# Third-column-group Winograd blocks of the tail: all later weight sums move from the Pool engine to the Vector engine, and the gating multiply moves behind the first bank read

A Trainium2 kernel in raw Bass, reviewed for correctness before it was run.

## The reference

~~~python
import functools
import jax, jax.numpy as jnp
from jax import lax
import numpy as np
D_MODEL = 1024
BATCH = 1
SEQ = 1024
DEPTH = 1
DEC_BATCH = 8
DEC_SEQ = 8
PAST_LEN = 8192
PAGE_SIZE = 128
N_META = 16
H_R = 8
HD_R = 64
C_R = H_R * HD_R
D_W_LORA = 64
D_A_LORA = 64
D_G_LORA = 128
P_R = 3 * C_R + D_W_LORA + D_A_LORA + D_G_LORA
LNX_EPS = 64e-5
H_A = 8
H_KV = 4
HD_A = 64
C_A = H_A * HD_A
C_KV = H_KV * HD_A
H_IDX = 8
D_IDX = 64
TOPK_MAX = 256
P_A = C_A + 2 * C_KV + H_IDX * D_IDX + H_IDX + D_IDX
ROPE_THETA = 500000.0
ROT_FRAC = 4
Q_BLOCK = 128
P_G = 2 * D_MODEL
N_IN = P_R + P_A + P_G
D_FF = ((8 * D_MODEL // 3 + 127) // 128) * 128
CONV_W = 3
RMS_EPS = 1e-6
kernel_name = 'hybrid_rwkv7_dsa_step'
def rms_norm(x, g):
    xf = x.astype(jnp.float32)
    y = xf * lax.rsqrt(jnp.mean(xf * xf, axis=-1, keepdims=True) + RMS_EPS)
    return (y * g.astype(jnp.float32)).astype(x.dtype)
def rope_partial(x, pos):
    d = x.shape[-1]
    rot = d // ROT_FRAC
    half = rot // 2
    inv = ROPE_THETA ** (-jnp.arange(half, dtype=jnp.float32) / half)
    ang = pos.astype(jnp.float32)[:, None] * inv[None, :]
    ang = ang.reshape((1, pos.shape[0]) + (1,) * (x.ndim - 3) + (half,))
    cos, sin = jnp.cos(ang), jnp.sin(ang)
    xf = x.astype(jnp.float32)
    x1, x2, rest = xf[..., :half], xf[..., half:rot], xf[..., rot:]
    out = jnp.concatenate([x1 * cos - x2 * sin, x2 * cos + x1 * sin, rest], axis=-1)
    return out.astype(x.dtype)
def split_cols(p):
    o = 0
    p_r = p[..., o:o + P_R]; o += P_R
    p_a = p[..., o:o + P_A]; o += P_A
    g_r = p[..., o:o + D_MODEL]; o += D_MODEL
    g_a = p[..., o:o + D_MODEL]
    return p_r, p_a, g_r, g_a
def _rwkv7_step(S, inp):
    r, dec, k, v, kk, a = inp
    sa = jnp.einsum('bhvk,bhk->bhv', S, -kk)
    S = S * dec[:, :, None, :] + sa[..., None] * (kk * a)[:, :, None, :] + v[..., None] * k[:, :, None, :]
    y = jnp.einsum('bhvk,bhk->bhv', S, r)
    return S, y
def rwkv7_branch(p_r, shift_prev, s_prev, lp):
    B, T, _ = p_r.shape
    f32 = jnp.float32
    prev = jnp.concatenate([shift_prev[:, None, :].astype(p_r.dtype), p_r[:, :-1]], axis=1)
    pm = p_r + (prev - p_r) * lp['rwkv_mu']
    r = pm[..., :C_R]
    k = pm[..., C_R:2 * C_R]
    v = pm[..., 2 * C_R:3 * C_R]
    o = 3 * C_R
    wd = pm[..., o:o + D_W_LORA]; o += D_W_LORA
    ad = pm[..., o:o + D_A_LORA]; o += D_A_LORA
    gd = pm[..., o:o + D_G_LORA]
    w = -jax.nn.softplus(-(lp['rwkv_w0'] + jnp.tanh(wd) @ lp['rwkv_w_w2'])) - 0.5
    decay = jnp.exp(-jnp.exp(w.astype(f32)))
    a = jax.nn.sigmoid(lp['rwkv_a0'] + ad @ lp['rwkv_w_a2'])
    g = jax.nn.sigmoid(gd) @ lp['rwkv_w_g2']
    heads = lambda t: t.reshape(B, T, H_R, HD_R).astype(f32)
    kk = heads(k * lp['rwkv_k_k'])
    kk = kk * lax.rsqrt(jnp.maximum(jnp.sum(kk * kk, axis=-1, keepdims=True), 1e-24))
    k = k * (1 + (a - 1) * lp['rwkv_k_a'])
    rh, kh, vh, ah, dh = heads(r), heads(k), heads(v), heads(a), heads(decay)
    xs = tuple(jnp.moveaxis(t, 1, 0) for t in (rh, dh, kh, vh, kk, ah))
    s_fin, y = lax.scan(_rwkv7_step, s_prev.astype(f32), xs)
    y = jnp.moveaxis(y, 0, 1)
    mean = jnp.mean(y, axis=-1, keepdims=True)
    var = jnp.mean(jnp.square(y - mean), axis=-1, keepdims=True)
    y = ((y - mean) * lax.rsqrt(var + LNX_EPS)).reshape(B, T, C_R)
    y = y * lp['rwkv_lnx_g'] + lp['rwkv_lnx_b']
    y = y + (jnp.sum(rh * kh * lp['rwkv_r_k'], axis=-1, keepdims=True) * vh).reshape(B, T, C_R)
    out = (y * g.astype(f32)).astype(p_r.dtype)
    return out, s_fin, p_r[:, -1]
def dsa_project(p_a, pos):
    B, T, _ = p_a.shape
    o = 0
    q = p_a[..., o:o + C_A].reshape(B, T, H_A, HD_A); o += C_A
    k = p_a[..., o:o + C_KV].reshape(B, T, H_KV, HD_A); o += C_KV
    v = p_a[..., o:o + C_KV].reshape(B, T, H_KV, HD_A); o += C_KV
    qi = p_a[..., o:o + H_IDX * D_IDX].reshape(B, T, H_IDX, D_IDX); o += H_IDX * D_IDX
    wi = p_a[..., o:o + H_IDX] * (H_IDX ** -0.5); o += H_IDX
    ki = p_a[..., o:o + D_IDX]
    return (rope_partial(q, pos), rope_partial(k, pos), v,
            rope_partial(qi, pos), wi, rope_partial(ki, pos))
def indexer_topk(qi, wi, ki_all, q_pos, n_top):
    sc = jnp.einsum('bqhd,bsd->bqhs', qi, ki_all).astype(jnp.float32) * (D_IDX ** -0.5)
    score = jnp.einsum('bqhs,bqh->bqs', jax.nn.relu(sc), wi.astype(jnp.float32))
    key_pos = jnp.arange(ki_all.shape[1])
    vis = key_pos[None, None, :] <= q_pos[None, :, None]
    score = jnp.where(vis, score, -jnp.inf)
    _, idx = lax.top_k(score, n_top)
    valid = idx <= q_pos[None, :, None]
    return idx, valid
def sparse_attend(q, k_sel, v_sel, valid):
    B, Q = q.shape[:2]
    qg = q.reshape(B, Q, H_KV, H_A // H_KV, HD_A)
    s = jnp.einsum('bqngd,bqknd->bqngk', qg, k_sel).astype(jnp.float32) * (HD_A ** -0.5)
    s = jnp.where(valid[:, :, None, None, :], s, -jnp.inf)
    p = jax.nn.softmax(s, axis=-1)
    o = jnp.einsum('bqngk,bqknd->bqngd', p.astype(v_sel.dtype), v_sel)
    return o.reshape(B, Q, C_A)
def dsa_prompt(q, k, v, qi, wi, ki, n_top):
    B, T = q.shape[:2]
    n_blk = -(-T // Q_BLOCK)
    pad = n_blk * Q_BLOCK - T
    def blocks(t):
        t = jnp.pad(t, [(0, 0), (0, pad)] + [(0, 0)] * (t.ndim - 2))
        return jnp.moveaxis(t.reshape((B, n_blk, Q_BLOCK) + t.shape[2:]), 1, 0)
    pos_b = jnp.arange(n_blk * Q_BLOCK).reshape(n_blk, Q_BLOCK)
    bidx = jnp.arange(B)[:, None, None]
    def one_block(xs):
        qb, qib, wib, pb = xs
        idx, valid = indexer_topk(qib, wib, ki, pb, n_top)
        return sparse_attend(qb, k[bidx, idx], v[bidx, idx], valid)
    o = lax.map(one_block, (blocks(q), blocks(qi), blocks(wi), pos_b))
    return jnp.moveaxis(o, 0, 1).reshape(B, n_blk * Q_BLOCK, C_A)[:, :T]
def dsa_sample(q, k, v, qi, wi, ki, cache_k, cache_v, cache_kidx, page_table):
    B, Q = q.shape[:2]
    past = page_table.shape[1] * PAGE_SIZE
    ki_past = cache_kidx[page_table].reshape(B, past, D_IDX).astype(ki.dtype)
    ki_all = jnp.concatenate([ki_past, ki], axis=1)
    q_pos = past + jnp.arange(Q)
    n_top = min(TOPK_MAX, (past + Q) // 4)
    idx, valid = indexer_topk(qi, wi, ki_all, q_pos, n_top)
    bidx = jnp.arange(B)[:, None, None]
    in_past = idx < past
    s_p = jnp.minimum(idx, past - 1)
    phys = page_table[bidx, s_p // PAGE_SIZE]
    off = s_p % PAGE_SIZE
    s_n = jnp.clip(idx - past, 0, Q - 1)
    def select(pool, new):
        return jnp.where(in_past[..., None, None], pool[phys, off].astype(new.dtype), new[bidx, s_n])
    return sparse_attend(q, select(cache_k, k), select(cache_v, v), valid)
def conv_ffn(h, conv_prev, lp):
    B, T, _ = h.shape
    u = h @ lp['w_up']
    a, b = u[..., :D_FF], u[..., D_FF:]
    ext = jnp.concatenate([conv_prev.astype(a.dtype), a], axis=1)
    c = lp['conv_b'] + ext[:, 0:T] * lp['conv_w'][0]
    for j in range(1, CONV_W):
        c = c + ext[:, j:j + T] * lp['conv_w'][j]
    y = (jax.nn.gelu(c, approximate=False) * b) @ lp['w_down']
    return y, ext[:, T:]
def trunk_layer(x, pos, attend, shift_prev, s_prev, conv_prev, lp):
    h = rms_norm(x, lp['norm1_g']) @ lp['w_in']
    p_r, p_a, g_r, g_a = split_cols(h)
    y_r, s_fin, shift_last = rwkv7_branch(p_r, shift_prev, s_prev, lp)
    q, k, v, qi, wi, ki = dsa_project(p_a, pos)
    y_a = attend(q, k, v, qi, wi, ki)
    merged = (jax.nn.sigmoid(g_r) * (y_r @ lp['w_br_rwkv'])
              + jax.nn.sigmoid(g_a) * (y_a @ lp['w_br_attn']))
    x = x + merged @ lp['w_out']
    f, conv_last = conv_ffn(rms_norm(x, lp['norm2_g']), conv_prev, lp)
    x = x + f
    return x, (k, v, ki, s_fin, shift_last, conv_last)
def setup_inputs(seed: int = 0) -> dict:
    key = jax.random.key(seed)
    keys = iter(jax.random.split(key, 48))
    nrm = lambda shape, scale: jax.random.normal(next(keys), shape, jnp.float32) * scale
    uni = lambda shape, lo, hi: jax.random.uniform(next(keys), shape, jnp.float32, lo, hi)
    n_pages = PAST_LEN // PAGE_SIZE
    n_used = DEC_BATCH * n_pages
    n_pool = n_used + n_used // 4
    perm = jax.random.permutation(next(keys), n_pool)
    page_table = perm[:n_used].reshape(DEC_BATCH, n_pages).astype(jnp.int32)
    L = DEPTH
    return {
        'x_prompt': nrm((BATCH, SEQ, D_MODEL), 1.0),
        'x_sample': nrm((DEC_BATCH, DEC_SEQ, D_MODEL), 1.0),
        'cache_k': nrm((L, n_pool, PAGE_SIZE, H_KV, HD_A), 1.0),
        'cache_v': nrm((L, n_pool, PAGE_SIZE, H_KV, HD_A), 1.0),
        'cache_kidx': nrm((L, n_pool, PAGE_SIZE, D_IDX), 1.0),
        'state_rwkv': nrm((L, DEC_BATCH, H_R, HD_R, HD_R), 0.5),
        'state_rwkv_shift': nrm((L, DEC_BATCH, P_R), 1.0),
        'state_ffn_conv': nrm((L, DEC_BATCH, CONV_W - 1, D_FF), 1.0),
        'page_table': page_table,
        'meta_tokens': nrm((N_META, D_MODEL), 1.0),
        'norm1_g': 1.0 + nrm((L, D_MODEL), 0.02),
        'w_in': nrm((L, D_MODEL, N_IN), D_MODEL ** -0.5),
        'rwkv_mu': uni((L, P_R), 0.0, 1.0),
        'rwkv_w0': uni((L, C_R), -6.0, 0.0),
        'rwkv_w_w2': nrm((L, D_W_LORA, C_R), 0.1),
        'rwkv_a0': nrm((L, C_R), 0.1),
        'rwkv_w_a2': nrm((L, D_A_LORA, C_R), D_A_LORA ** -0.5),
        'rwkv_w_g2': nrm((L, D_G_LORA, C_R), D_G_LORA ** -0.5),
        'rwkv_k_k': 0.85 + nrm((L, C_R), 0.02),
        'rwkv_k_a': 1.0 + nrm((L, C_R), 0.02),
        'rwkv_r_k': nrm((L, H_R, HD_R), 0.1),
        'rwkv_lnx_g': 1.0 + nrm((L, C_R), 0.02),
        'rwkv_lnx_b': nrm((L, C_R), 0.02),
        'w_br_rwkv': nrm((L, C_R, D_MODEL), C_R ** -0.5),
        'w_br_attn': nrm((L, C_A, D_MODEL), C_A ** -0.5),
        'w_out': nrm((L, D_MODEL, D_MODEL), D_MODEL ** -0.5),
        'norm2_g': 1.0 + nrm((L, D_MODEL), 0.02),
        'w_up': nrm((L, D_MODEL, 2 * D_FF), D_MODEL ** -0.5),
        'conv_w': nrm((L, CONV_W, D_FF), CONV_W ** -0.5),
        'conv_b': nrm((L, D_FF), 0.02),
        'w_down': nrm((L, D_FF, D_MODEL), D_FF ** -0.5),
        'final_norm_g': 1.0 + nrm((D_MODEL,), 0.02),
    }
def reference(x_prompt, x_sample, cache_k, cache_v, cache_kidx, state_rwkv, state_rwkv_shift,
              state_ffn_conv, page_table, meta_tokens, norm1_g, w_in, rwkv_mu, rwkv_w0, rwkv_w_w2,
              rwkv_a0, rwkv_w_a2, rwkv_w_g2, rwkv_k_k, rwkv_k_a, rwkv_r_k, rwkv_lnx_g, rwkv_lnx_b,
              w_br_rwkv, w_br_attn, w_out, norm2_g, w_up, conv_w, conv_b, w_down, final_norm_g):
    B = x_prompt.shape[0]
    meta = jnp.broadcast_to(meta_tokens[None].astype(x_prompt.dtype), (B, N_META, x_prompt.shape[2]))
    xp = jnp.concatenate([meta, x_prompt], axis=1)
    T = xp.shape[1]
    xs = x_sample
    past = page_table.shape[1] * PAGE_SIZE
    pos_p = jnp.arange(T)
    pos_s = past + jnp.arange(xs.shape[1])
    n_top_p = min(TOPK_MAX, x_prompt.shape[1] // 4)
    new_p, new_s = [], []
    for l in range(DEPTH):
        lp = {
            'norm1_g': norm1_g[l], 'w_in': w_in[l], 'rwkv_mu': rwkv_mu[l], 'rwkv_w0': rwkv_w0[l],
            'rwkv_w_w2': rwkv_w_w2[l], 'rwkv_a0': rwkv_a0[l], 'rwkv_w_a2': rwkv_w_a2[l],
            'rwkv_w_g2': rwkv_w_g2[l], 'rwkv_k_k': rwkv_k_k[l], 'rwkv_k_a': rwkv_k_a[l],
            'rwkv_r_k': rwkv_r_k[l], 'rwkv_lnx_g': rwkv_lnx_g[l], 'rwkv_lnx_b': rwkv_lnx_b[l],
            'w_br_rwkv': w_br_rwkv[l], 'w_br_attn': w_br_attn[l], 'w_out': w_out[l],
            'norm2_g': norm2_g[l], 'w_up': w_up[l], 'conv_w': conv_w[l], 'conv_b': conv_b[l],
            'w_down': w_down[l],
        }
        xp, st_p = trunk_layer(
            xp, pos_p, functools.partial(dsa_prompt, n_top=n_top_p),
            jnp.zeros((B, P_R), xp.dtype), jnp.zeros((B, H_R, HD_R, HD_R), jnp.float32),
            jnp.zeros((B, CONV_W - 1, D_FF), xp.dtype), lp)
        xs, st_s = trunk_layer(
            xs, pos_s,
            functools.partial(dsa_sample, cache_k=cache_k[l], cache_v=cache_v[l],
                              cache_kidx=cache_kidx[l], page_table=page_table),
            state_rwkv_shift[l], state_rwkv[l], state_ffn_conv[l], lp)
        new_p.append(st_p)
        new_s.append(st_s)
    stk = lambda lst, i: jnp.stack([e[i] for e in lst], axis=0)
    y_prompt = rms_norm(xp, final_norm_g)[:, N_META:]
    y_sample = rms_norm(xs, final_norm_g)
    return (y_prompt, y_sample,
            stk(new_p, 0), stk(new_p, 1), stk(new_p, 2), stk(new_p, 3), stk(new_p, 4), stk(new_p, 5),
            stk(new_s, 0), stk(new_s, 1), stk(new_s, 2), stk(new_s, 3), stk(new_s, 4), stk(new_s, 5))
_drawn_inputs = setup_inputs
def setup_inputs(seed=0):
    import zlib
    import numpy as np
    out = dict(_drawn_inputs(seed))
    spreads = {}
    factors = {'rwkv_k_k': 2.702,
     'rwkv_k_a': 2.809,
     'rwkv_lnx_g': 8.0,
     'rwkv_lnx_b': 8.0,
     'norm2_g': 2.77,
     'conv_b': 5.433,
     'final_norm_g': 2.894}
    for name, (base, spread) in spreads.items():
        noise = np.random.default_rng([zlib.crc32(name.encode()), seed]).standard_normal(out[name].shape)
        drawn = base * np.exp(spread * noise) if base else spread * noise
        out[name] = __import__('jax').numpy.asarray(drawn.astype(out[name].dtype))
    for name, factor in factors.items():
        out[name] = (out[name] * factor).astype(out[name].dtype)
    return out
~~~

## The kernel before

This version passed the check below.

Parts that the change does not touch are left out, as marked.

~~~python
import concourse.bass as bass
from concourse import mybir
from contextlib import ExitStack
F32 = mybir.dt.float32
I32 = mybir.dt.int32
U32 = mybir.dt.uint32
ALU = mybir.AluOpType
ACT = mybir.ActivationFunctionType
AX = mybir.AxisListType
D = 1024
KD = D // 128
N_META, SEQ = 16, 1024
TP = N_META + SEQ
NSEQ, QS = 8, 8
TS = NSEQ * QS
R = TP + TS
BLOCKS = [(r, min(128, R - r)) for r in range(0, R, 128)]
NB = len(BLOCKS)
EPS = 1e-6
HD = 64
P_R, P_A = 1792, 1608
CQ, CK, CQI, CKI, CV, CWI = 0, 512, 768, 1280, 1344, 1600
PAST, PAGE, NPAGES, NPOOL = 8192, 128, 64, 640
TOPK = 256
BIG = 1e30
LOW, TAKEN = -3.0e38, -3.3e38
DFF = 2816
def project_attention(nc, I, xT, ident, T, k_out, v_out, ki_out, S):
    NC4 = P_A // 4
    HALF_K = KD // 2
    PIECES = [(0, 128), (128, 512), (512, R)]
    with ExitStack() as sc:
        sc.enter_context(nc.cleanup_on_exit())
        W = sc.enter_context(nc.sbuf_tensor("pa_W", [128, 4, KD, NC4], F32))
        X = sc.enter_context(nc.sbuf_tensor("pa_X", [128, 3, D], F32))
        junk = sc.enter_context(nc.sbuf_tensor("pa_junk", [128, D], F32))
        ss = sc.enter_context(nc.sbuf_tensor("pa_ss", [128, NB], F32))
        rs = sc.enter_context(nc.sbuf_tensor("pa_rs", [128, NB], F32))
        mhalf = sc.enter_context(nc.sbuf_tensor("pa_mhalf", [128, 1], F32))
        ones = sc.enter_context(nc.sbuf_tensor("pa_ones", [128, 128], F32))
        diag = sc.enter_context(nc.sbuf_tensor("pa_diag", [128, 2, 128], F32))
        g = sc.enter_context(nc.sbuf_tensor("pa_g", [128, KD], F32))
        H = sc.enter_context(nc.sbuf_tensor("pa_H", [128, 2, P_A], F32))
        KID = sc.enter_context(nc.sbuf_tensor("pa_KID", [128, 2, 128], F32))
        cs = sc.enter_context(nc.sbuf_tensor("pa_cs", [128, NB, 2, 8], F32))
        t = sc.enter_context(nc.sbuf_tensor("pa_t", [128, 4, 21, 8], F32))
        PG = sc.enter_context(nc.psum_tensor("pa_PG", [128, 4, 512], F32))
        PT = sc.enter_context(nc.psum_tensor("pa_PT", [128, 12, 128], F32))
        PR = sc.enter_context(nc.psum_tensor("pa_PR", [128, 512], F32))
        written, loaded, w_in, x_in = (
            [nc.alloc_semaphore(name=f"pa_{n}{i}") for i in range(k)]
            for n, k in (("written", 2), ("loaded", 3), ("w_in", 5), ("x_in", 3)))
        (g_in, ident_in, cs_in, gained, summed, rooted, gemm_done, copied, roped, turned, stored, spread,
         levelled) = (
            nc.alloc_semaphore(name=f"pa_{n}")
# ... lines 56 to 230 left out
CH = 64
COLS = [(0, 368), (368, 368), (736, 368)]
def prompt_and_project(nc, I, S, E, T, xT, KX, kx_in, ya_out, ya_dram, PM_dram, shift_out, gates, ident):
    QB = [(i, min(128, TP - 128 * i), min(128 * (i + 1), TP)) for i in (8, 7, 6, 5, 4, 3, 2, 1, 0)]
    chunks = lambda m: [(c, min(512, m - c)) for c in range(0, m, 512)]
    SEL = [j for j, (_, _, m) in enumerate(QB) if m > TOPK]
    NS = len(SEL)
    PW16 = TP // 8
    ROUNDS, SPACING = 33, 12
    NT = P_R // 128
    NU = 3 * (NT + 2 * D // 128)
    with ExitStack() as sc:
        sc.enter_context(nc.cleanup_on_exit())
        def sb(name, shape, dt=F32):
            return sc.enter_context(nc.sbuf_tensor(f"dp_{name}", shape, dt))
        NR = 6
        RL = sb("RL", [128, NR, 512])
        SCORE = sb("SCORE", [128, sum(x for _, _, x in QB)])
# ... lines 249 to 251 left out
        P = sb("P", [128, 4, TP])
        PTS = sb("PTS", [128, 2, 9, 128])
        peak, npeak, den = (sb(n, [128, 4]) for n in ("peak", "npeak", "den"))
        YB = sb("YB", [128, 2, 4, 128])
        QZ = sb("QZ", [128, 2, 128])
        QIZ, WD, WZ = sb("QIZ", [128, 128]), sb("WD", [16, 128]), sb("WZ", [128, 16])
        later = sb("later", [128, 128])
        PACK, part, same = sb("PACK", [128, PW16]), sb("part", [128, 1]), sb("same", [128, 128])
        W = sb("W", [128, 2, KD, 256])
        PX = sb("PX", [128, 2, 1 + TP + NSEQ * 9])
        PMT = sb("PMT", [128, 2, R])
        mu, rest = sb("mu", [128, NT]), sb("rest", [128, NT])
        sh = sb("sh", [128, NT, NSEQ])
        SH = sb("SH", [128, NT, 1 + NSEQ])
        PS = sc.enter_context(nc.psum_tensor("dp_PS", [128, 8, 512], F32))
        PTB = [PS[:, x].rearrange("p (e n) -> p e n", e=4) for x in (4, 6)]
        PO = PS[:, 5]
# ... lines 269 to 272 left out
        (small_in, later_in, dotted, rectified, weighted, scored, peaked, expd, normed, tiled, untiled, summed, placed,
         zeroed, padded, turned, gathered, masked, spread, early_in, indexed, product, copied, mixed, sent, packed,
         same_in, tallied, totalled) = (nc.alloc_semaphore(name=f"dp_{n}") for n in names)
        w_in, gate_out, pm_out, spilled = (
            [nc.alloc_semaphore(name=f"dp_{n}{i}") for i in range(2)]
            for n in ("w_in", "gate_out", "pm_out", "spilled"))
        groups = lambda m: [(t, min(4, -(-m // 128) - t)) for t in range(0, -(-m // 128), 4)]
        NQ = len(QB)
        HEADS = [(0, None)] + [(j, h) for j in range(1, NQ) for h in range(8)]
        NH = len(HEADS)
        size = lambda u: (QB[HEADS[u][0]][2], 128 if u == 0 else QB[HEADS[u][0]][1])
        pieces = lambda j: [(c, w, h) for c, w in chunks(QB[j][2]) for h in (range(8) if j else (None,))]
        ORDER = [SEL[1], SEL[0]] + SEL[2:]
# ... lines 286 to 290 left out
        NTEAM = len(teams)
        small = lambda x: size(teams[x][0])[0] <= 512
        EVERY = 20
        AMONG = len(all_pieces) // EVERY
# ... lines 295 to 297 left out
        AHEAD = NU - sum(fills(x) for x in range(NTEAM))
# ... lines 299 to 307 left out
        with nc.Block() as block:
# ... lines 309 to 502 left out
            def _(act):
# ... lines 504 to 580 left out
                for x, team in enumerate(teams):
# ... lines 582 to 586 left out
                    if fills(x):
                        evacuate(fill_of[x])
                    if not small(x):
                        for u in teams[x + 1]:
                            exponential(u)
# ... lines 592 to 617 left out
            def _(dve):
# ... lines 619 to 767 left out
                for x, team in enumerate(teams):
# ... lines 769 to 771 left out
                    for u in team:
                        normalise(u)
                    if not small(x):
                        for u in teams[x + 1]:
                            peak_of(u)
                    for j in late_choice.get(x, []):
                        choose(j)
HALF = (PAST + QS) // 2
def sample_scores(nc, I, E, low, KX, SCT, kx_in, ya_out, sent, PM_dram, SC, ident):
    NR = 4 * 4
    with ExitStack() as sc:
        sc.enter_context(nc.cleanup_on_exit())
        def sb(name, shape, dt=F32):
            return sc.enter_context(nc.sbuf_tensor(f"ss_{name}", shape, dt))
        KXI = sb("KXI", [128, 2, 64, 2, HD])
        KT = sb("KT", [128, 2, 64, 128])
        RL = sb("RL", [128, 8, 512])
        RLQ = sb("RLQ", [128, 4, QS])
        SCQ = sb("SCQ", [128, QS])
        WB = sb("WB", [128, 4, 2, 32])
        swapped = sb("swapped", [128, 4])
        PK = sc.enter_context(nc.psum_tensor("ss_PK", [128, 2, 4, 128], F32))
        PS = sc.enter_context(nc.psum_tensor("ss_PS", [128, 4, 512], F32))
        PW = sc.enter_context(nc.psum_tensor("ss_PW", [128, 2, 512], F32))
        names = ("woven", "turned", "evacuated", "dotted", "rectified", "weighted", "placed", "ready",
                 "own_dotted", "own_rectified", "own_weighted", "own_placed", "own_sent", "low_in")
        (woven, turned, evacuated, dotted, rectified, weighted, placed, ready,
         own_dotted, own_rectified, own_weighted, own_placed, own_sent,
         low_in) = (nc.alloc_semaphore(name=f"ss_{n}") for n in names)
# ... lines 801 to 948 left out
def rwkv_factors(nc, I, PM_dram, PM, low, F, PL, pats, pats_in, sc_sent):
    PML, wa2, vec = low["PML"], low["wa2"], low["vec"]
    PARTS = [(0, 384), (384, 384), (768, 336)]
    RESETS = [[(0, 384, CH)], [(384, 768, CH)], [(768, SEQ, CH), (SEQ, TP, TP - SEQ), (TP, R, QS)]]
    NV = 4 * len(PARTS)
    BEFORE = 4
    RATE = float(2.718281828459045 ** -0.5)
    with ExitStack() as sc:
        sc.enter_context(nc.cleanup_on_exit())
        def sb(name, shape, dt=F32):
            return sc.enter_context(nc.sbuf_tensor(f"rf_{name}", shape, dt))
# ... lines 960 to 967 left out
        W0, W1, A0, A1, G0, G1, PC = (
            sc.enter_context(nc.psum_tensor(f"rf_P{i}", [128, 512], F32)) for i in range(7))
        PW, PA, PG = (W0, W1), (A0, A1), (G0, G1)
        PK, PB = PW, PA
# ... lines 972 to 974 left out
        (small_in, keep_in, hsum_in, k_in, r_in, v_in, squared, sq_done, bounded, rooted, inverted, w_done, a_done,
         g_done, back_done, bonus_done, w_read, a_read, g_read, summed, mapped, normed, bonused, exps,
         bonus_read) = (nc.alloc_semaphore(name=f"rf_{n}") for n in names)
        at = lambda u: (u // 4, u % 4, slice(PARTS[u // 4][0], sum(PARTS[u // 4])), PARTS[u // 4][1])
        with nc.Block() as block:
# ... lines 980 to 1078 left out
            def _(dve):
# ... lines 1080 to 1114 left out
                for u in range(NV):
                    j, c, cols, w = at(u)
                    A, B = F["A"][:, c, cols], F["B"][:, c, cols]
# ... lines 1118 to 1138 left out
def rwkv_chunks(nc, I, PM, F, PL, pats, pats_in, M, soon, s_out, ss_out, yr_dram, ya_dram, SC_dram, gates, ident):
    with ExitStack() as sc:
        sc.enter_context(nc.cleanup_on_exit())
        def sb(name, shape, dt=F32):
            return sc.enter_context(nc.sbuf_tensor(f"rc_{name}", shape, dt))
        XP = sb("XP", [128, 5, 4, CH])
        masks, seqm, lng, pairs, hsum, hback = (
            pats[n] for n in ("masks", "seqm", "lng", "pairs", "hsum", "hback"))
        RM, RN = (sb(n, [128, 3, 4, 128]) for n in ("RM", "RN"))
        MV, BK = (sb(n, [128, 4, 4, 128]) for n in ("MV", "BK"))
# ... lines 1149 to 1151 left out
        US = sb("US", [128, 4, CH])
        ST = sb("ST", [128, 4, CH])
        SS = sb("SS", [128, 4, NSEQ, CH])
        big, big2 = (sb(n, [128, NSEQ, CH]) for n in ("big", "big2"))
        var = sb("var", [8, 2, 256])
        SQ = sb("SQ", [128, 4, 256])
        LV = sc.enter_context(nc.psum_tensor("rc_LV", [128, 2, 2, 512], F32))
        G0, G1, C0, C1 = (sc.enter_context(nc.psum_tensor(f"rc_P{i}", [128, 512], F32)) for i in range(4))
# ... lines 1160 to 1166 left out
        (started, padded, gram, g_dve, g_act, w1_done, w1_read, wt_read, u_done, u_read, y_done, y_read,
         s_done, s_read, spread, ss_done, ss_read, ss_new, ss_in, mean_done, centred, squared, var_done, var_read,
         deviated, rooted, back_done, gated, yr_ready) = (nc.alloc_semaphore(name=f"rc_{n}") for n in names)
        yr_out = nc.alloc_semaphore(name="rc_yr_out")
        z_ready, q_done, q_read, z_done = (
            [nc.alloc_semaphore(name=f"rc_{n}{i}") for i in range(2)]
            for n in ("z_ready", "q_done", "q_read", "z_done"))
        MQ, EYE = 12, 17
        halves = lambda P: P[:, :].rearrange("p (c n) -> p c n", c=4)
        half = lambda P: P[:, 0:4 * CH].rearrange("p (c n) -> p c n", c=4)
        SAMPLE, SHORT = 0, 17
        NCK = 18
        HEADS = (slice(0, 64), slice(64, 128))
        YR = F["B"]
        YC = [(256 * b, 256) for b in range(4)] + [(1024, R - 1024)]
        LASTB = len(YC) - 1
# ... lines 1183 to 1199 left out
        RH, AL, BE, KK, VV = range(5)
# ... lines 1201 to 1649 left out
NF = DFF // 128
NK = TOPK + TS
BY_POOL, LISTED, FLIP, F0 = 12, 3, 12, 14
CUTS = ((0, 0), (0, 7), (1, 4))
CHUNKS = ((0, 8), (8, 16), (16, NF))
BLOCKS3 = []
for _c, (_lo, _hi) in enumerate(CHUNKS):
    BLOCKS3 += [("up", _f) for _f in range(_lo + (_c > 0), _hi + (_hi < NF))] + [("down", _c, _p) for _p in range(4)]
W3 = 368
def merge_tiles(base, arena):
# ... lines 1660 to 1684 left out
def tail(nc, I, S, M, soon, gates, yr_dram, ya_dram, v_out, conv_out, y, ident):
    W = W3
    PW = TP - 2 * W
    HALF_F = NF // 2
    H = W // 2
    with ExitStack() as sc:
        sc.enter_context(nc.cleanup_on_exit())
        def sb(name, shape, dt=F32):
            return sc.enter_context(nc.sbuf_tensor(f"tl_{name}", shape, dt))
        KV, SC, VAL, IDX, YT, G, WM, XR = (M[n] for n in ("KV", "SC", "VAL", "IDX", "YT", "G", "WM", "XR"))
# ... lines 1695 to 1699 left out
        MT = HT[:, 0:KD]
        WU = sb("WU", [128, 2, KD * 2 * 128])
        WD = sb("WD", [128, 3, HALF_F * 128])
        T = sb("T", [128, 2, 3, W + 2])
        TOTAL = sb("TOTAL", [128, W])
        RS = sb("RS", [128, W])
        AL = sb("AL", [128, NF, 2])
        YROW = sb("YROW", [128, 2, 512])
        CL = sb("CL", [128, NF, 1 + NSEQ, 2])
# ... lines 1709 to 1718 left out
        NM = sb("NM", [64, NK])
        PHT = sb("PHT", [128, 128], I32)
        KGT = sb("KGT", [128, 4, 2, 256])
        QTS, KTS = sb("QTS", [128, 4, TS]), sb("KTS", [128, 2, TS])
        VN = sb("VN", [TS, 256])
        QF, E8 = sb("QF", [128, 2, 2, 128]), sb("E8", [64, 2, 128])
        P = sb("P", [128, 2, NK])
        PTS = sb("PTS", [128, 2, 3, 128])
        st = sb("st", [128, 2, 4])
        YQ = sb("YQ", [128, 256])
        YAS = sb("YAS", [128, 4, TS])
        R0, R1, R2, PSUM_S, K0, K1, PSS, PY = (
            sc.enter_context(nc.psum_tensor(f"tl_P{i}", [128, 512], F32)) for i in range(8))
        RB, KB, PV = (R0, R1, R2), (K0, K1), PSUM_S
        WARM = sb("WARM", [128, 1])
        RAW = [WU[:, 0], WU[:, 1], M["raw"]]
        WS, TX, HB = (M[n] for n in ("WS", "TX", "HB"))
        part1, part2, part3, part5 = (M["parts"][:, i] for i in range(4))
        AA = T[:, :, :, :].rearrange("p a i n -> p (a i n)")[:, 0:2 * 386].rearrange("p (a n) -> p a n", a=2)
        CC, BB = M["CC"], M["BB"]
        BANK_A, BANK_B, BANK_D, BANK_E = R0, R1, R2, K0
        LROW = WU[:, :, :].rearrange("p i n -> p (i n)")[:, 0:3 * D].rearrange("p (b n) -> p b n", b=3)
# ... lines 1741 to 1749 left out
        (small_in, list_in, late_in, zeroed, branched, merged, projected, x1_done, squared,
# ... lines 1751 to 1755 left out
         tapped, conv3, curved3, multiplied, pair_done) = (
             nc.alloc_semaphore(name=f"tl_{n}") for n in names)
        freed = [nc.alloc_semaphore(name=f"tl_freed{i}") for i in range(3)]
        wu_in, wd_in, kv_in, y_out, raw_in, sum_made = (
            [nc.alloc_semaphore(name=f"tl_{n}{i}") for i in range(k)]
            for n, k in (("wu_in", 2), ("wd_in", 3), ("kv_in", 4), ("y_out", 2), ("raw_in", 3), ("sum_made", 4)))
        wm_in, g_in, xr_in, yr_in, ya_in, sc_in, sent = (
            soon[n] for n in ("wm_in", "g_in", "xr_in", "yr_in", "ya_in", "sc_in", "sent"))
        order = []
        for g in range(4):
            if g < 3:
                order += [("branch", g, u) for u in range(16)] + [("out", g, t) for t in range(KD)]
            if 0 < g < 3:
                order += [("rows", g - 1, i) for i in range(6)]
            if g < 2:
                order += [(x, g, f) for f in range(NF) for x in "ab"] + [("down", g, t) for t in range(KD)]
        use = {k: n for n, k in enumerate(order)}
        bank = lambda *k: RB[use[k] % 3]
        col = lambda g: slice(W * g, W * g + W)
        BY_PE, LAST = 2, 6
        sq_before = lambda n: KD * min(n, BY_PE) + (KD - LAST + 1) * max(n - BY_PE, 0)
        row_blocks = [(128 * i, min(128, W - 128 * i)) for i in range(3)]
        LAST_BANKS = ((K1, PSS, PY), (PSUM_S, BANK_A, BANK_B))
        SUM3 = BANK_D
        uses = [sum(1 for n in use.values() if n % 3 == r) for r in range(3)]
        NBL = len(BLOCKS3)
        depth = lambda n: 4 if BLOCKS3[n][0] == "up" else (CHUNKS[BLOCKS3[n][1]][1] - CHUNKS[BLOCKS3[n][1]][0]) // 2
        raw_at = lambda n: RAW[n % 3][:, 0:512 * depth(n)].rearrange("p (e k m) -> p e k m", e=4, m=128)
        sums_at = lambda n: WS[:, n % 2, 0:512 * depth(n)].rearrange("p (e k m) -> p e k m", e=4, m=128)
        down0 = [sum(4 * 128 * 4 * (hi - lo) // 2 for lo, hi in CHUNKS[:c]) for c in range(3)]
        half = (slice(0, H), slice(H, W))
        def weight_sum(eng, n, j):
            raw, ws = raw_at(n), sums_at(n)
            if j in (0, 2):
                eng.wait_ge(raw_in[n % 3], 16 * (n // 3 + 1))
                if n >= 2:
                    eng.wait_ge(d_made, 2 * n - 2)
            else:
                eng.wait_ge(sum_made[j // 2 if j == 1 else 1], n + 1)
            if j == 0:
                eng.tensor_tensor(ws[:, 0], raw[:, 2], raw[:, 3], ALU.add).then_inc(sum_made[0], 1)
            if j == 1:
                eng.tensor_tensor(ws[:, 1], ws[:, 0], raw[:, 0], ALU.subtract).then_inc(sum_made[1], 1)
            if j == 2:
                eng.tensor_tensor(ws[:, 2], raw[:, 0], raw[:, 2], ALU.subtract).then_inc(sum_made[2], 1)
            if j == 3:
                eng.tensor_tensor(ws[:, 3], raw[:, 1], ws[:, 1], ALU.subtract).then_inc(sum_made[3], 1)
        with nc.Block() as block:
            @block.sync
            def _(sp):
                def load_wm(i):
                    g, m = i // 16, i % 16
                    if i < 2:
                        return
                    q = (i - 2) % 16
                    if q < KD:
                        sp.wait_ge(branched, 16 * ((i - 2) // 16) + 2 * q + 2)
                    else:
                        sp.wait_ge(projected, KD * ((i - 2) // 16) + q - KD + 1)
                    src = I["wb"][:, m] if m < KD else I["wo"][:, m - KD]
                    sp.dma_start(WM[:, i % 2, :], src).then_inc(wm_in[i % 2], 16)
                def load_gate(u):
                    g, i = u // 16, u % 16
                    if u < 4:
                        return
                    sp.wait_ge(merged, u - 3)
                    sp.dma_start(G[:, u % 4, :], gates[KD * (i % 2) + i // 2][:, col(g)]).then_inc(g_in[u % 4], 16)
                def load_x(i):
                    if i < 2:
                        return
                    sp.wait_ge(x1_done, 16 * ((i - 2) // KD) + (i - 2) % KD + 1)
# ... lines 1827 to 1843 left out
                def load_block(n):
# ... lines 1845 to 1848 left out
                    else:
                        sp.wait_ge(d_made, 2 * n - 4)
                    what = BLOCKS3[n]
                    o = 0 if what[0] == "up" else down0[what[1]] + 512 * depth(n) * what[2]
                    src = I["wu"][:, what[1]] if what[0] == "up" else I["wq"][:, o:o + 512 * depth(n)]
                    sp.dma_start(RAW[n % 3][:, 0:512 * depth(n)], src).then_inc(raw_in[n % 3], 16)
                for g in range(3):
# ... lines 1856 to 1897 left out
                    else:
                        for n in range(3, NBL):
                            load_block(n)
                sp.wait_ge(conv_last, NF)
# ... lines 1902 to 1911 left out
            def _(pe):
# ... lines 1913 to 1978 left out
                def last_rows():
                    pe.wait_ge(gained, 6)
                    pe.wait_ge(a_taken, 2 * NBL)
                    pe.wait_ge(b_taken, 2 * NBL)
                    for t in (4, 5):
                        last_turn(t, (0, 1, 2))
                    pe.wait_ge(gained, KD)
                    last_turn(6, (0, 1, 2))
                    for b in range(3):
                        last_turn(7, (b,)).then_inc(last_turned, 1)
                    pe.wait_ge(d_taken, 2 * NBL)
                    pe.wait_ge(totalled, (LAST - 1) * 3 + LAST)
                    pe.wait_ge(squared, KD * 6)
# ... lines 1992 to 1994 left out
                    last.then_inc(last_summed, 1)
                def up(g, f, j):
                    i = NF * g + f
                    if j == 0:
# ... lines 1999 to 2006 left out
                    last.then_inc((a_done, b_done)[j], 1)
                def down(g, t, h):
                    i = 2 * KD * g + 2 * t + h
                    pe.wait_ge(wd_in[i % 3], 16 * (i // 3 + 1))
                    out = take("down", g, t) if h == 0 else bank("down", g, t)
                    for e in range(HALF_F):
                        f = HALF_F * h + e
# ... lines 2014 to 2022 left out
                def block3(n):
                    what, kk = BLOCKS3[n], depth(n)
                    raw, ws = raw_at(n), sums_at(n)
                    if what[0] == "up":
                        left = lambda k: XN[:, k, half[0]]
                        left2 = lambda k: XN[:, 4 + k, half[0]]
# ... lines 2029 to 2041 left out
                    pe.wait_ge(raw_in[n % 3], 16 * (n // 3 + 1))
                    if what[0] == "down":
                        pe.wait_ge(multiplied, min(CHUNKS[what[1]][1], NF - 1))
                    pe.wait_ge(a_taken, 2 * n)
                    product(BANK_A, raw[:, 0], left, True).then_inc(a_made, 1)
                    if n == 0:
                        pe.wait_ge(tx_done, 2)
                    if what[0] == "down":
                        pe.wait_ge(pair_done, CHUNKS[what[1]][1] // 2)
                    pe.wait_ge(sum_made[1], n + 1)
# ... lines 2052 to 2125 left out
                for g in range(3):
# ... lines 2127 to 2134 left out
                    for f in range(NF):
# ... lines 2136 to 2138 left out
                        for j in range(2):
                            if g == 1 and f >= F0:
# ... lines 2141 to 2144 left out
                                slot(s)
                            up(g, f, j)
                    for t in range(KD):
                        for h in range(2):
                            down(g, t, h)
                        if g == 0 and t >= 1:
                            sum_tile(1, t - 1)
# ... lines 2152 to 2154 left out
                pe.wait_ge(evacuated, TS)
                for n in range(NBL):
                    block3(n)
                    if n == NBL - 3:
                        pe.wait_ge(expd, TS // 4)
                        pe.wait_ge(untiled, TS // 4)
# ... lines 2161 to 2163 left out
                        for t in range(2):
                            last_turn(t, range(3))
                    if n == NBL - 2:
                        pe.wait_ge(gained, 4)
                        for t in range(2, 4):
                            last = last_turn(t, range(3))
                        last.then_inc(last_turned, 1)
                last_rows()
            def conv_add(eng, g, f):
                i, s = NF * g + f, f % 2
                eng.wait_ge(a_read, i + 1)
                if g < 2:
                    eng.tensor_tensor(C[:, s, :], T[:, s, 0, 0:W], T[:, s, 1, 0:W], ALU.add)
                    eng.drain()
                    eng.tensor_tensor(C[:, s, :], C[:, s, :], T[:, s, 2, 0:W], ALU.add)
                else:
                    cq = C[:, s, PW:W].rearrange("p (b q) -> p b q", q=QS)
                    eng.tensor_tensor(C[:, s, 0:PW], T[:, s, 0, 0:PW], T[:, s, 1, 0:PW], ALU.add)
                    eng.tensor_tensor(cq, TQ[:, s, 0], TQ[:, s, 1], ALU.add)
                    eng.drain()
                    eng.tensor_tensor(C[:, s, 0:PW], C[:, s, 0:PW], T[:, s, 2, 0:PW], ALU.add)
                    eng.tensor_tensor(cq, cq, TQ[:, s, 2], ALU.add)
                eng.drain().then_inc(convolved, 1)
            def gate_up(eng, g, f):
                i, s = NF * g + f, f % 2
                eng.wait_ge(curved, i + 1)
                eng.wait_ge(b_read, i + 1)
                eng.tensor_tensor(HT[:, f, :], C[:, s, :], BC[:, s, :], ALU.mult)
                eng.drain().then_inc(ht_done, 1)
            @block.scalar
            def _(act):
                def square(i):
# ... lines 2196 to 2203 left out
                    if n == 5 and t % 2:
                        act.wait_ge(right_done, NBL - 3 + t // 2)
                    to = TOTAL[:, :] if n >= BY_PE and t == 0 else SQ[:, t % 2, :]
                    act.activation(to, X1[:, t, :], ACT.Square).then_inc(squared, 1)
# ... lines 2208 to 2298 left out
                def left_a(n):
                    f = BLOCKS3[n][1]
                    act.wait_ge(a_made, 2 * n + 2)
                    if f >= 2:
# ... lines 2303 to 2319 left out
                for g in range(3):
# ... lines 2321 to 2350 left out
                    root(2 * g + 1)
                for n in range(NBL):
                    before = BLOCKS3[n - 1] if n else ("none",)
                    if before[0] == "up":
                        first_tap(before[1])
                    keep1(n)
                    if before[0] == "up":
                        curve3(before[1])
                    if before[0:2] == ("down", 2):
                        for t in (2 * before[2], 2 * before[2] + 1):
                            square(40 + t)
                        if n == NBL - 1:
                            act.activation(WARM[:, :], eps[:, :], ACT.Sqrt)
                    keep5(n)
                    if BLOCKS3[n][0] == "up":
                        left_a(n)
                for t in (6, 7):
# ... lines 2368 to 2379 left out
            def _(pool):
# ... lines 2381 to 2415 left out
                    pool.tensor_copy(AA[:, f % 2, 0:2], AL[:, f, :])
                    pool.tensor_copy(AA[:, f % 2, 306:386].rearrange("p (b q) -> p b q", q=10)[:, :, 0:2],
                                     cst[:, f])
                    pool.drain().then_inc(edged, 1)
                def keep_last(f):
                    pool.wait_ge(a_right, f + 1)
                    pool.tensor_copy(CL[:, f, 0, :], AA[:, f % 2, 304:306])
                    pool.tensor_copy(CL[:, f, 1:, :],
                                     AA[:, f % 2, 306:386].rearrange("p (b q) -> p b q", q=10)[:, :, 8:10])
                    pool.drain().then_inc(conv_last, 1)
                def right(n):
                    what = BLOCKS3[n]
                    pool.wait_ge(b_taken, 2 * n + 2)
                    pool.wait_ge(d_taken, 2 * n + 1)
                    if what[0] == "up":
                        f = what[1]
                        if f >= 2:
                            pool.wait_ge(multiplied, f - 1)
                        pool.tensor_tensor(BB[:, f % 2, half[1]], part3[:, n % 2, :], part5[:, n % 2, :], ALU.add)
                    else:
                        x = X1[:, 2 * what[2] + 1, half[1]]
                        pool.tensor_tensor(x, x, part3[:, n % 2, :], ALU.add)
                        pool.drain()
                        pool.tensor_tensor(x, x, part5[:, n % 2, :], ALU.add)
                    pool.drain().then_inc(right_done, 1)
                for j in (0, 1, 3, 2):
                    weight_sum(pool, 0, j)
                for n in range(NBL):
                    if n and BLOCKS3[n - 1][0] == "up":
                        keep_last(BLOCKS3[n - 1][1])
                    if BLOCKS3[n][0] == "up":
                        edge(BLOCKS3[n][1])
                    if n + 1 < NBL:
                        weight_sum(pool, n + 1, 0)
                        weight_sum(pool, n + 1, 2)
                    right(n)
            @block.vector
            def _(dve):
                def topk(i):
                    r = i // 3
                    if i % 3 == 0:
                        dve.max(v8[:, :], SC)
                        dve.drain()
                    elif i % 3 == 1:
                        dve.max_index(i8[:, :], v8[:, :], SC)
                        dve.drain()
                    else:
                        dve.match_replace(SC, v8[:, :], SC, TAKEN)
                        dve.tensor_copy(VAL[:, 8 * r:8 * r + 8], v8[:, :])
                        dve.tensor_copy(IDX[:, 8 * r:8 * r + 8], i8[:, :])
                        dve.drain()
                def steps(a, b):
                    for i in range(a, min(b, 96)):
                        topk(i)
                def branch(g, u):
                    t, j = u // 2, u % 2
                    i = 16 * g + u
                    x = G[:, i % 4, :]
                    dve.wait_ge(g_ready, i + 1)
                    dve.wait_ge(branched, i + 1)
                    b = bank("branch", g, u)[:, 0:W]
                    if j == 0:
                        dve.tensor_tensor(MT[:, t, :], x, b, ALU.mult)
                        dve.drain().then_inc(freed[use["branch", g, u] % 3], 1)
                    else:
                        dve.tensor_tensor(x, x, b, ALU.mult)
                        dve.drain().then_inc(freed[use["branch", g, u] % 3], 1)
# ... lines 2483 to 2492 left out
                def add_down(g, t):
                    dve.wait_ge(half_done, 2 * KD * g + 2 * t + 2)
                    dve.tensor_tensor(X1[:, t, :], X1[:, t, :], bank("down", g, t)[:, 0:W], ALU.add)
                    dve.drain().then_inc(x1_done, 1)
                    dve.drain().then_inc(freed[use["down", g, t] % 3], 1)
                def total(n, t):
                    if n >= BY_PE and 1 <= t < LAST + (n == 5):
# ... lines 2500 to 2615 left out
                def convolve(f):
# ... lines 2617 to 2621 left out
                    dve.drain().then_inc(conv3, 1)
                def multiply(n):
                    f = BLOCKS3[n][1]
                    q = f // 2
                    hb = HB[:, q % 5]
# ... lines 2627 to 2642 left out
                def take2(n):
                    dve.wait_ge(a_taken, 2 * n + 1)
                    dve.wait_ge(b_made, 2 * n + 1)
                    dve.tensor_tensor(part2[:, n % 2, :], part1[:, n % 2, :], BANK_B[:, 0:H], ALU.add).then_inc(b_taken, 1)
                    if BLOCKS3[n][0] == "down":
                        x = X1[:, 2 * BLOCKS3[n][2], half[1]]
                        dve.drain()
                        dve.tensor_tensor(x, x, part2[:, n % 2, :], ALU.add)
                def take3(n):
                    if BLOCKS3[n][0] == "down":
                        x = X1[:, 2 * BLOCKS3[n][2], half[0]]
                        dve.wait_ge(a_made, 2 * n + 2)
                        dve.tensor_tensor(x, x, BANK_A[:, 0:H], ALU.add).then_inc(a_taken, 1)
# ... lines 2656 to 2660 left out
                def take_rest(n):
                    what = BLOCKS3[n]
                    if what[0] == "up":
                        f = what[1]
                        dve.wait_ge(e_made, n + 1)
# ... lines 2666 to 2687 left out
                def gain(p):
                    for t in (2 * p, 2 * p + 1):
                        if t % 2:
                            dve.wait_ge(right_done, NBL - 3 + p)
                        dve.tensor_scalar(XN[:, t, :], X1[:, t, :], gains[:, 1, t:t + 1], None,
                                          ALU.mult).then_inc(gained, 1)
# ... lines 2694 to 2729 left out
                        lists()
                    if g == 2:
                        mix_norm()
                        continue
                    if g == 1:
                        first = BY_POOL
                        dve.wait_ge(ht_done, NF + BY_POOL)
                        for f in range(first, NF):
                            if g == 1 and f >= F0:
                                slot(2 * (f - F0))
                                slot(2 * (f - F0) + 1)
                            conv_add(dve, g, f)
                            if f > first:
                                gate_up(dve, g, f - 1)
                        gate_up(dve, g, NF - 1)
                    for t in range(KD):
                        if g == 1:
                            for h in range(3):
                                s = 2 * (NF - F0) + 3 * t + h
                                if s < 36:
                                    slot(s)
                        add_down(g, t)
                        if t:
                            total(2 * g + 1, t - 1)
                        if g == 0:
                            if t == 0:
                                steps(62, 64)
                            if t < KD - 1:
                                steps(64 + 2 * t, 66 + 2 * t)
                    total(2 * g + 1, KD - 1)
                    scale(2 * g + 1)
                for n in range(NBL):
                    if n and BLOCKS3[n - 1][0] == "up":
                        convolve(BLOCKS3[n - 1][1])
                        multiply(n - 1)
                    take2(n)
                    if BLOCKS3[n][0:2] == ("down", 2) and BLOCKS3[n][2]:
                        p = BLOCKS3[n][2] - 1
                        gain(p)
                        for t in (2 * p, 2 * p + 1):
                            total(5, t)
                    if n + 1 < NBL:
                        weight_sum(dve, n + 1, 1)
                        weight_sum(dve, n + 1, 3)
                    take3(n)
                    take_rest(n)
                gain(3)
                total(5, 6)
                dve.wait_ge(last_rooted, 1)
                dve.reciprocal(RS[:, 0:2], RS[:, 0:2])
                dve.reciprocal(RS[0:112, 2:3], RS[0:112, 2:3])
                dve.drain().then_inc(last_inverted, 1)
                for b, (r, n) in enumerate(row_blocks):
                    dve.wait_ge(last_turned, b + 2)
                    dve.tensor_scalar(LROW[0:n, b, 512:D], LAST_BANKS[1][b][0:n, :], RS[0:n, b:b + 1], None,
                                      ALU.mult).then_inc(last_scaled, 1)
def program(nc, I, O, stop=99):
    ctx = ExitStack()
    with ctx:
        def sb(name, shape, dt=F32):
            return ctx.enter_context(nc.sbuf_tensor(name, shape, dt))
        def scratch(name, shape):
            return nc.dram_tensor(name, shape, F32).ap()
        ident = sb("ident", [128, 128])
        S = {"qT": scratch("qT", (128, 4, TS)), "kT": scratch("kT", (128, 2, TS)),
             "wi": scratch("wi", (TS, 8))}
        PM_dram = scratch("PM_dram", (P_R // 128, 128, R))
        yr_dram, ya_dram = scratch("yr_dram", (128, 4, R)), scratch("ya_dram", (128, 4, TP))
        SC = scratch("SC_dram", (128, HALF))
        gates = scratch("gates", (2 * D // 128, 128, R))
        base = sb("base", [128, 15876])
        early, at_E, PML, vec = base[:, 0:13248], base[:, 13248:13640], base[:, 13640:15848], base[:, 15848:15876]
        E = {"QB": at_E[:, 0:256].rearrange("p (a n) -> p a n", a=4), "KQ": at_E[:, 256:320],
             "wcol": at_E[:, 320:324], "sel": at_E[:, 324:388].rearrange("p (a n) -> p a n", a=2),
             "half": at_E[:, 388:389], "pt": sb("pt", [128, 8], I32), "idx": sb("idx", [128, 8], I32)}
        low = {"PML": PML.rearrange("p (a n) -> p a n", a=2), "wa2": early[:, 8192:8704],
               "vec": vec.rearrange("p (a n) -> p a n", a=7)}
        xT = early[:, 0:KD * R].rearrange("p (k r) -> p k r", k=KD)
        KX = [early[:, 8832:12928], early[:, 0:4096]]
        SCT = early[:, 4096:8192].rearrange("p (a r n) -> p a r n", a=2, r=4)
        F = {n: early[:, 4 * R * i:4 * R * i + 4 * R].rearrange("p (c r) -> p c r", c=4)
             for i, n in enumerate(("B", "G", "RKK"))}
        signals = lambda n, k: [nc.alloc_semaphore(name=f"{n}{i}") for i in range(k)]
        kx_in, ya_out, sc_sent = signals("kx_in", 2), signals("ya_out", 2), signals("sc_sent", 2)
        soon = {"wm_in": signals("wm_in", 2), "g_in": signals("g_in", 4), "xr_in": signals("xr_in", 2)}
        soon.update({n: nc.alloc_semaphore(name=n) for n in ("yr_in", "ya_in", "sc_in", "sent")})
        with ExitStack() as hold:
            def sh(name, shape):
                return hold.enter_context(nc.sbuf_tensor(name, shape, F32))
            T = {"QT": sh("QT", [128, 4, R]), "QIT": early[:, 8832:13248].rearrange("p (c r) -> p c r", c=4),
# ... lines 2820 to 2825 left out
        PM = arena[:, :].rearrange("p (t r) -> p t r", t=16)
        F["A"] = PM[:, 12:16]
        M = merge_tiles(base, arena)
        with ExitStack() as hold:
            def sr(name, shape):
                return hold.enter_context(nc.sbuf_tensor(name, shape, F32))
            PL = sr("PL", [128, 4, 25])
            pats = {"masks": sr("masks", [128, 18, CH]), "seqm": sr("seqm", [128, NSEQ]), "lng": sr("lng", [128, 4]),
                    "pairs": sr("pairs", [128, 128]), "hsum": sr("hsum", [128, 4, 8]), "hback": sr("hback", [8, 4, 128])}
            pats_in = nc.alloc_semaphore(name="pats_in")
# ... lines 2836 to 2839 left out
def shape_constants():
# ... lines 2841 to 2844 left out
    pos = np.concatenate([np.arange(TP), np.tile(PAST + np.arange(QS), NSEQ)]).astype(f)
# ... lines 2846 to 2865 left out
    return {
# ... lines 2867 to 2875 left out
        "hback32": np.tile(np.concatenate([of_pair, np.zeros((128, 4, 24))], 2).transpose(2, 1, 0), (3, 1, 1)).astype(f),
        "hsum": of_pair.astype(f), "hback": of_pair.transpose(2, 1, 0).astype(f),
        "keep": np.tile(keep, (128, 1)),
# ... lines 2879 to 2918 left out
_OUTS = {"y": (R, D), "k": (R, 256), "v": (R, 256), "ki": (R, 64), "shift": (128, 14, 1 + NSEQ),
         "state_p": (128, 4, 64), "state_s": (128, 4, NSEQ, 64), "conv": (128, NF, 1 + NSEQ, 2)}
def kernel(**inputs):
# ... lines 2922 to 2927 left out
    for name, v in {**shape_constants(), **laid_out(given)}.items():
        v = np.ascontiguousarray(v)
        arrays[f"in_{name}"] = v
        args[name] = nc.dram_tensor(f"in_{name}", v.shape, mybir.dt.from_np(v.dtype), kind="ExternalInput").ap()
    outs = {n: nc.dram_tensor(f"out_{n}", s, F32, kind="ExternalOutput").ap() for n, s in _OUTS.items()}
# ... lines 2933 to 2948 left out
~~~

## The change

The four weight combinations that each block of the last column group after the first needs were split between GpSimd and VectorE, with a semaphore hand-off inside every such block. This version lets VectorE form all four for every block after the first, with a drain before each sum that reads an earlier one, so that GpSimd keeps only edges, `keep_last`, the right-hand adds and the first block's sums. `multiply(n - 1)` moves behind `take2(n)`, so bank B is released sooner. It stays in front for the first block of the last down chunk, which needs its result at once.

~~~diff
--- before.py
+++ after.py
@@ -1790,8 +1790,9 @@
                 eng.wait_ge(raw_in[n % 3], 16 * (n // 3 + 1))
                 if n >= 2:
                     eng.wait_ge(d_made, 2 * n - 2)
             else:
+                eng.drain()
                 eng.wait_ge(sum_made[j // 2 if j == 1 else 1], n + 1)
             if j == 0:
                 eng.tensor_tensor(ws[:, 0], raw[:, 2], raw[:, 3], ALU.add).then_inc(sum_made[0], 1)
             if j == 1:
@@ -2444,11 +2445,8 @@
                     if n and BLOCKS3[n - 1][0] == "up":
                         keep_last(BLOCKS3[n - 1][1])
                     if BLOCKS3[n][0] == "up":
                         edge(BLOCKS3[n][1])
-                    if n + 1 < NBL:
-                        weight_sum(pool, n + 1, 0)
-                        weight_sum(pool, n + 1, 2)
                     right(n)
             @block.vector
             def _(dve):
                 def topk(i):
@@ -2758,20 +2756,25 @@
                                 steps(64 + 2 * t, 66 + 2 * t)
                     total(2 * g + 1, KD - 1)
                     scale(2 * g + 1)
                 for n in range(NBL):
-                    if n and BLOCKS3[n - 1][0] == "up":
+                    after_up = n > 0 and BLOCKS3[n - 1][0] == "up"
+                    at_once = BLOCKS3[n] == ("down", 2, 0)
+                    if after_up:
                         convolve(BLOCKS3[n - 1][1])
-                        multiply(n - 1)
+                        if at_once:
+                            multiply(n - 1)
                     take2(n)
                     if BLOCKS3[n][0:2] == ("down", 2) and BLOCKS3[n][2]:
                         p = BLOCKS3[n][2] - 1
                         gain(p)
                         for t in (2 * p, 2 * p + 1):
                             total(5, t)
+                    if after_up and not at_once:
+                        multiply(n - 1)
                     if n + 1 < NBL:
-                        weight_sum(dve, n + 1, 1)
-                        weight_sum(dve, n + 1, 3)
+                        for j in (0, 1, 2, 3):
+                            weight_sum(dve, n + 1, j)
                     take3(n)
                     take_rest(n)
                 gain(3)
                 total(5, 6)
~~~

## The check

The check is the build for the chip, then a run in the instruction-level simulator with its race detector on. The run must end, and the outputs must be finite and agree with the reference within bounds. The ways it can end:

A. it passes
B. a data race: two accesses to the same memory (SBUF, PSUM or DRAM) that nothing orders, a PSUM bank conflict among them
C. a semaphore race: a wait that different increments can meet, or an increment or clear that is not ordered with a wait and can change what the wait sees
D. deadlock or hang: instructions wait on each other for ever, whether the build finds the cycle, the simulator stops, or the run times out
E. NaN or inf turns up in an output or on the way
F. wrong values: finite, but they differ from the reference by more than the check allows
G. a read of memory that was never written or still holds another tile's data, or an access out of bounds
H. the build refuses the kernel: no space, an operand or instruction that the hardware rules do not allow, or a check of the builder such as low-precision accumulation
I. the chip stops the program with an error

## The review, before the run

**Order of the moved multiply.** `BLOCKS3` has 34 entries: ups 0–8, four downs, ups 9–16, four downs, ups 17–21, four downs.
- Block 9, `("down", 0, 0)`, needs `multiplied` ≥ 8. Feature 7 is multiplied in trip 8, after `take2(8)`, and block 8 is an up.
- Block 21 needs 16. Feature 15 is multiplied in trip 20.
- Block 30 needs `pair_done` ≥ 11 before its B product, hence feature 21. `at_once` puts that multiply before `take2(30)`. No cycle.
- On ScalarE, `keep1(n)` comes before `curve3`, so outside the `at_once` block `take2(n)` does not wait on the curve. `convolve` still comes first and ends in a drain.
- `right(n)` waits for `multiplied` ≥ f-1, an earlier VectorE trip. Safe.

**Same-engine dependence.** `ws[:, 1]` reads `ws[:, 0]`, and `ws[:, 3]` reads `ws[:, 1]`. Each now has `eng.drain()` plus a wait on the producer's completion count. The Trainium skill's VectorE page asks for a semaphore wait in such a case. Safe.

**Reuse of RAW and WS.** VectorE waits on `raw_in` and, from block 2, on `d_made` ≥ 2n-2, which retires block n-2 from the same WS slot. `load_block(n)` waits for `d_made` ≥ 2n-4, which retires block n-3. Earlier users of WS slot 1 on Pool are covered for block 1: `take2(0)` needs `b_made` ≥ 1, behind TensorE's wait on Pool's `sum_made[1]`. Shapes, formulas and numerics are unchanged.

**Semaphore totals.** Pool adds one to each `sum_made` for block 0. VectorE adds 33 for blocks 1–33. Counts match n+1.

**Who makes which increment: the doubtful place.** Pool runs `for j in (0, 1, 3, 2): weight_sum(pool, 0, j)`. VectorE, in trip 0, runs `take2(0)` and then sums 0, 1, 2, 3 for block 1. With n = 1 the guard `if n >= 2` skips the `d_made` wait. Before sum 2, VectorE has waited on:
- `a_taken` ≥ 1, from ScalarE;
- `b_made` ≥ 1, from TensorE's first B product;
- `raw_in[1]` ≥ 16, from a DMA;
- `sum_made[0]` ≥ 2, whose second increment is now its own.

The shown code puts only `pe.wait_ge(sum_made[1], n + 1)` ahead of that B product. It orders Pool's increments of `sum_made[0]` and `sum_made[1]` before VectorE's. It does not cover Pool's later sums 3 and 2.

So Pool's block-0 increment and VectorE's block-1 increment of `sum_made[2]` are unordered, and likewise for `sum_made[3]`. If TensorE waits for them after the first B product, as the Winograd order suggests, its block-0 wait for count 1 can be met by either engine. With Pool slow, VectorE's increment could let TensorE read block 0's `ws[:, 2]` or `ws[:, 3]` unwritten.

The old version did not have this hole. VectorE's sum 1 for block 1 waited for `sum_made[0]` ≥ 2, which Pool supplied in `weight_sum(pool, 1, 0)`, behind all four block-0 sums in Pool's program. `sum_made[2]` was incremented by Pool alone. The change removes that hand-off and adds no replacement.

From block 2 on, `d_made` ≥ 2 closes the question, so only the first hand-over is exposed. In time Pool is probably far ahead and the numbers would come out right, but the detector judges order. Hidden lines could rescue it if TensorE waited for all block-0 sums before the first B product.

Least trust: the first VectorE `weight_sum` for block 1, on `sum_made[2]` and `sum_made[3]`.

Chances: A 0.29, B 0.07, C 0.56, D 0.03, E 0.01, F 0.01, G 0.01, H 0.01, I 0.01.

Forecast: C

## The result

The version failed with a semaphore race.

~~~text
SemaphoreRace: DVE (I-23397) increments semaphore 211:tl_sum_made2 from 1 to 2 and is not ordered after PE (I-17399)'s wait for it >= 1, which can be met by Pool (I-21367) (incremented it to 1) and also by this update: on hardware the wait may pass after either.
~~~

## The repair

A later version passed the same check. Against the failing version:

~~~diff
--- before.py
+++ after.py
@@ -1780,18 +1780,20 @@
         uses = [sum(1 for n in use.values() if n % 3 == r) for r in range(3)]
         NBL = len(BLOCKS3)
         depth = lambda n: 4 if BLOCKS3[n][0] == "up" else (CHUNKS[BLOCKS3[n][1]][1] - CHUNKS[BLOCKS3[n][1]][0]) // 2
         raw_at = lambda n: RAW[n % 3][:, 0:512 * depth(n)].rearrange("p (e k m) -> p e k m", e=4, m=128)
         sums_at = lambda n: WS[:, n % 2, 0:512 * depth(n)].rearrange("p (e k m) -> p e k m", e=4, m=128)
         down0 = [sum(4 * 128 * 4 * (hi - lo) // 2 for lo, hi in CHUNKS[:c]) for c in range(3)]
         half = (slice(0, H), slice(H, W))
         def weight_sum(eng, n, j):
             raw, ws = raw_at(n), sums_at(n)
+            if n == 1:
+                eng.wait_ge(sum_made[j], 1)
             if j in (0, 2):
                 eng.wait_ge(raw_in[n % 3], 16 * (n // 3 + 1))
                 if n >= 2:
                     eng.wait_ge(d_made, 2 * n - 2)
             else:
                 eng.drain()
                 eng.wait_ge(sum_made[j // 2 if j == 1 else 1], n + 1)
             if j == 0:
                 eng.tensor_tensor(ws[:, 0], raw[:, 2], raw[:, 3], ALU.add).then_inc(sum_made[0], 1)
~~~

## Why

The fault is a hand-over of counting semaphores from one engine to another, with nothing that orders the two engines' increments of `sum_made[2]`. Pool still makes block 0's sums with `for j in (0, 1, 3, 2):` and `weight_sum(pool, 0, j)`. The change deletes Pool's `weight_sum(pool, n + 1, 0)` and `weight_sum(pool, n + 1, 2)`, and VectorE now runs `for j in (0, 1, 2, 3):` with `weight_sum(dve, n + 1, j)`.

The tool's values place the event. Each block adds one to `sum_made[2]`: Pool for block 0, then VectorE for blocks 1 to 33. The step "from 1 to 2" is therefore VectorE's sum 2 for block 1, issued in its trip n = 0. The wait "for it >= 1" fits TensorE's wait for block 0, in the n+1 form of `pe.wait_ge(sum_made[1], n + 1)`. Its own line is among those left out.

In code order, Pool runs sums 0, 1, 3, 2 of block 0. TensorE makes the A product, waits on `sum_made[1]`, and goes on to the B product. VectorE's `take2(0)` waits for `b_made` ≥ 1 and goes on to block 1. On the lines shown, that chain proves only that Pool's sums 0 and 1 are done. VectorE's sum 2 then waits only on `raw_in[1]`, because `if n >= 2:` skips the `d_made` wait for n = 1.

Pool's increment and VectorE's increment of `sum_made[2]` can thus come in either order. TensorE's wait for 1 could pass on VectorE's, before Pool has written block 0's `ws[:, 2]`. In the simulated run Pool came first, as "incremented it to 1" shows; the detector objects to the missing order.

Before the change, Pool alone incremented `sum_made[2]`. `sum_made[3]` did pass from Pool to VectorE, but VectorE first waited for `sum_made[0]` ≥ 2. Pool supplied that in `weight_sum(pool, 1, 0)`, after all of its block 0 sums. Moving that sum to VectorE made the second of the two increments VectorE's own, so the same wait now proves only Pool's sum 0 of block 0.

The repair adds `if n == 1:` and `eng.wait_ge(sum_made[j], 1)`. Only VectorE calls `weight_sum` with n = 1, so each of its four first increments now follows Pool's increment of the same semaphore. VectorE's update can still come before TensorE's wait, but only when block 0's sum is already complete, so the wait can no longer pass early. This is a cure and not a silencing. Pool's four block 0 sums never wait for VectorE's block 1 sums, so it adds no cycle.

The wait matters for j = 2, which the tool named. By the same reading `sum_made[3]` was open in the failing version too, but once the wait for j = 2 is there, the one for j = 3 looks redundant: VectorE's sum 3 comes behind its sum 2, and Pool's sum 3 of block 0 comes ahead of Pool's sum 2. For j = 0 and j = 1 it looks redundant, since the `b_made` chain already orders them. A smaller repair was not run.

From block 2 on, `d_made` ≥ 2 appears to retire TensorE's block 0 (the lines that raise it are left out), and VectorE is the only incrementer left. The moved `multiply(n - 1)`, `at_once` and `eng.drain()` stay in the passing version unchanged, so they are not the cause.

The evidence does not settle whether `sum_made[3]` would have been reported next, nor whether the outputs of the failing version would have been right.

## On a chip

Yes in principle: the semaphore count does not tell which engine raised it, so if Pool fell behind, TensorE could multiply with `ws[:, 2]` of block 0 before Pool had written it, and the result would be silently wrong. The tool message says as much with "on hardware the wait may pass after either", and the rest follows from the code. How likely this timing is on a chip is not shown; in the simulated run Pool came first.

## The review in hindsight

The review forecast C and named the right place. The deciding step was to list what VectorE has waited on before block 1's sum 2, and to see that `pe.wait_ge(sum_made[1], n + 1)` covers Pool's sums 0 and 1 but not the later 3 and 2 of `for j in (0, 1, 3, 2):`.

It also found what the old version had relied on: VectorE's wait for `sum_made[0]` ≥ 2, which Pool used to supply. The repair restores that order with direct waits.

TensorE's own waits on `sum_made[2]` and `sum_made[3]` are on lines left out. The review said which arrangement of them could rescue the code, and so left A at 0.29. The message supports `sum_made[2]`; the claim for `sum_made[3]` rests on the same reasoning, not on a message.

## What to carry to other kernels

When a change moves work that increments a counting semaphore to another engine, find the first increment by the new engine and prove that it follows the last one by the old engine. A matching total says nothing about this. Look also for waits whose last increment used to come from the old engine and now comes from the new engine itself: such a wait may no longer order the new engine behind the old engine's later work. Check the first trips by hand, because guards such as `if n >= 2:` can skip the waits that protect the steady state.
